# A change to a kernel

A Trainium2 kernel in raw Bass. Each change is traced through the code before it is run; then its result is given, and at the end why.

## The inputs

From the reference program:

~~~python
D_MODEL = 1024
BATCH = 1
SEQ = 1024
DEPTH = 2
DEC_BATCH = 8
DEC_SEQ = 8
PAST_LEN = 4096
PAGE_SIZE = 128
HEAD_DIM = 64
A_HEADS = 8
A_KV_HEADS = 2
A_GROUP = A_HEADS // A_KV_HEADS
A_WINDOW = 128
A_Q = A_HEADS * HEAD_DIM
A_KV = A_KV_HEADS * HEAD_DIM
B_WIDTH = D_MODEL // 2
CONV_WIDTH = 3
C_WIDTH = D_MODEL // 2
POOL_WINDOWS = (2, 4, 8, 16)
C_GROUPS = len(POOL_WINDOWS)
C_GROUP_WIDTH = C_WIDTH // C_GROUPS
POOL_MAX = max(POOL_WINDOWS)
D_HEADS = 8
D_QKV = D_HEADS * HEAD_DIM
D_BRANCHES = ((128, 1), (512, 4), (2048, 16))
D_WINDOW_MAX = max(w for w, _ in D_BRANCHES)
EVEN_IN = A_Q + 2 * A_KV + 3 * B_WIDTH
EVEN_MIX = A_Q + B_WIDTH
ODD_IN = C_WIDTH + 3 * D_QKV
ODD_MIX = C_WIDTH + D_QKV
D_MLP = 4 * D_MODEL
N_EVEN = (DEPTH + 1) // 2
N_ODD = DEPTH // 2
DEEPNORM_ALPHA = (2 * DEPTH) ** 0.25
DEEPNORM_BETA = (8 * DEPTH) ** -0.25
LN_EPS = 1e-5
kernel_name = "hybrid_swa_conv_pool_dilated_step"
~~~

The reference program's inputs, by name, type and shape:

~~~text
x_prompt: float32 [1, 1024, 1024]
x_sample: float32 [8, 8, 1024]
cache_a_k: float32 [1, 8, 128, 2, 64]
cache_a_v: float32 [1, 8, 128, 2, 64]
state_b_conv: float32 [1, 8, 2, 512]
state_c_pool: float32 [1, 8, 15, 512]
cache_d_k: float32 [1, 8, 2048, 8, 64]
cache_d_v: float32 [1, 8, 2048, 8, 64]
even_w_in: float32 [1, 1024, 2304]
even_b_in: float32 [1, 2304]
a_sinks: float32 [1, 8]
b_conv_w: float32 [1, 3, 512]
even_w_out: float32 [1, 1024, 1024]
even_b_out: float32 [1, 1024]
odd_w_in: float32 [1, 1024, 2048]
odd_b_in: float32 [1, 2048]
c_w_group: float32 [1, 4, 128, 128]
c_scale: float32 [1, 512]
odd_w_out: float32 [1, 1024, 1024]
odd_b_out: float32 [1, 1024]
mlp_w1: float32 [2, 1024, 4096]
mlp_w2: float32 [2, 4096, 1024]
ln1_g: float32 [2, 1024]
ln1_b: float32 [2, 1024]
ln2_g: float32 [2, 1024]
ln2_b: float32 [2, 1024]
~~~

## The kernel

This version passes the check below. Parts that the changes do not touch are left out, as marked.

~~~python
import numpy as np
import concourse.bass as bass
from concourse import mybir
from contextlib import ExitStack
P = 128
D_MODEL, SEQ, DEC_BATCH, DEC_SEQ = 1024, 1024, 8, 8
NS = DEC_BATCH * DEC_SEQ
NT = SEQ + NS
KC = D_MODEL // P
HD = 64
A_HEADS, A_WINDOW = 8, 128
B_WIDTH, CONV_W = 512, 3
# ... lines 13 to 34 left out
C_EBIN = 0
C_CONV = C_EBIN + EVEN_IN
C_EBOUT = C_CONV + CONV_W * 4
C_OBIN = C_EBOUT + KC
C_CSCALE = C_OBIN + ODD_IN
C_OBOUT = C_CSCALE + 4
# ... lines 41 to 47 left out
U_OOUT = U_OIN + 3 * ODD_IN + 12
H_UNITS = 12 * N_HB
XS_IN, XS_MIX0, XS_LN0, XS_LN1, XS_MIX1, XS_LN2 = 0, 3, 6, 30, 54, 57
XS_LN = (XS_LN0, XS_LN1, XS_LN2)
NB_D = 10
KEYS_D = NB_D * P + NS
# ... lines 54 to 59 stand in the diff
    return U_EIN + 12 * s + (8 + j + 1 if s < 4 else 4 + j + 1)
def build(nc, io):
    F32, F32R = mybir.dt.float32, mybir.dt.float32r
    ALU, ACT, AX = mybir.AluOpType, mybir.ActivationFunctionType, mybir.AxisListType
    ctx = ExitStack()
    with ctx:
        place = [nc.sbuf_base + (-nc.sbuf_base) % 64]
        def at(name, shape, dtype, offset):
            return nc.alloc_sbuf_tensor_at(name, shape, dtype, offset=offset)
        def room(nbytes):
            o = place[0]
            place[0] += -(-nbytes // 64) * 64
            return o
        def small(name, shape):
            n = 4
            for s in shape[1:]:
                n *= s
            return at(name, shape, F32, room(n))
        R = KC * NT * 4
        o_xr, o_hr, o_xs = room(R), room(R), room(2 * R)
        o_ws, o_wr, o_scr = room(NSLOT * 8192), room(NRAW * 4096), room(18432)
        X = at("X", [P, KC, NT], F32, o_xr)
        XS = at("XS", [P, 2, KC, NT], F32R, o_xs)
        HID = at("HID", [P, 2, 4, NT], F32R, o_hr)
        Y = at("Y", [P, KC, NT], F32, o_hr)
# ... lines 85 to 92 left out
        CB = at("CB", [P, 2 + SEQ], F32, q + 8960)
# ... lines 94 to 98 left out
        BAS = at("BAS", [P, 4, 192], F32, q + 30016)
# ... lines 100 to 103 left out
        BA = at("BA", [P, 2, 4, 256], F32, o_scr + 10240)
        VT0 = at("VT0", [P, 2, 384], F32, o_scr)
        KTD = at("KTD", [P, 4, NT], F32, o_xr)
        VD = at("VD", [P, 8, 512], F32, o_xr + R // 2)
        PA = at("PA", [P, 16 + SEQ], F32, o_scr)
        PB = at("PB", [P, 16 + SEQ], F32, o_scr + 4160)
        PO = at("PO", [P, NT], F32, o_scr + 8320)
        SA = at("SA", [P, DEC_BATCH, 23], F32, o_scr + 12672)
# ... lines 112 to 121 stand in the diff
        SMS = at("SMS", [P, KEYS_D], F32, o_scr)
        PTS = at("PTS", [P, NB_D + 1, P], F32, o_scr + 5376)
        BS = at("BS", [P, KEYS_D], F32, o_scr + 11008)
        BNEW = at("BNEW", [P, DEC_BATCH, NS], F32, o_scr + 16384)
        QBD = at("QBD", [P, 2, 4, 32], F32, o_xr + 33792)
        IDN = small("IDN", [P, P])
        COLS = small("COLS", [P, N_COLS])
        SINK = small("SINK", [P, 12])
        RC = small("RC", [P, 4, 16])
        CS = small("CS", [P, 4, DEC_BATCH, 2 + DEC_SEQ])
        BCO = small("BCO", [P, 4, 2])
        KN = small("KN", [NS, 512])
        VN = small("VN", [NS, 512])
        US = small("US", [P, 4, DEC_BATCH, POOL_HIST + DEC_SEQ])
        UO = small("UO", [P, 4, POOL_HIST])
        BNS = small("BNS", [P, 12])
        MV = small("MV", [P, 2])
        VE = small("VE", [P, 1])
        SD = small("SD", [P, 1])
        RS = small("RS", [P, 1])
        NW = small("NW", [P, 1])
        MX = small("MX", [P, 2, 4])
        MXS = small("MXS", [P, 3])
        NM = small("NM", [P, 2, 4])
        DS = small("DS", [P, 4])
# ... lines 147 to 153 stand in the diff
        def bank(b, n=512):
            return PS[:, b, 0:n]
        def sem(name):
            return ctx.enter_context(nc.semaphore(name))
        x_in = [sem(f"x_in{g}") for g in range(3)]
        xr_in = [[sem(f"xr{l}_in{g}") for g in range(3)] for l in range(2)]
# ... lines 160 to 176 left out
        sd_mm, sd_max, sd_exp, ptd_mm, ptd_evac = sem("sd_mm"), sem("sd_max"), sem("sd_exp"), sem("ptd_mm"), sem("ptd_evac")
        od_mm, od_evac = sem("od_mm"), sem("od_evac")
        ks_in, vs_in, bs_in = sem("ks_in"), sem("vs_in"), sem("bs_in")
        ktc_mm, ktc_evac, qbd_ready, ss_mm, ss_max, ss_exp = (
            sem("ktc_mm"), sem("ktc_evac"), sem("qbd_ready"), sem("ss_mm"), sem("ss_max"), sem("ss_exp"))
        pts_mm, pts_evac, os_mm, os_evac = sem("pts_mm"), sem("pts_evac"), sem("os_mm"), sem("os_evac")
        bco_ready, uo_ready, qbd_zero, po_ready = sem("bco_ready"), sem("uo_ready"), sem("qbd_zero"), sem("po_ready")
        ss_taken = sem("ss_taken")
        qp_zero, qp_ready, sd_prob = sem("qp_zero"), sem("qp_ready"), sem("sd_prob")
        os_scaled, ost_mm = sem("os_scaled"), sem("ost_mm")
        copied, stored_a, stored_d, stored_y = sem("copied"), sem("stored_a"), sem("stored_d"), sem("stored_y")
        def col(i, n=P):
            return COLS[0:n, i:i + 1]
        def tile_rows(t):
            return NS if t == N_TILES - 1 else P
        def job_a(n):
            qb, half = divmod(n, 2)
# ... lines 194 to 205 stand in the diff
        def _(sp):
            def weight(t, first=0):
                if t >= NRAW:
                    sp.wait_ge(w_split, t - NRAW + 1)
                sp.dma_start(WR[:, t % NRAW, :], io["w"][t, :, :]).then_inc(w_in[t % NRAW], 16)
            def weight_loop(i, t0, j):
# ... lines 212 to 225 left out
            sp.dma_start(io["a_k"][:, :], KTA[:, SEQ - A_WINDOW:SEQ]).then_inc(stored_a, 16)
# ... lines 227 to 250 left out
            for h in range(2):
                sp.dma_start(TH[:, h, :], io["th"][h, :, :]).then_inc(th_in[h], 16)
# ... lines 253 to 259 left out
            load_cache(KCD, "cache_d_k", 0, ks_in)
# ... lines 261 to 270 left out
            for c in range(4):
                sp.dma_start(io["d_k"][:, c, :], KTD[:, c, 0:SEQ]).then_inc(stored_d, 16)
# ... lines 273 to 280 left out
            for b in range(1, DEC_BATCH):
                sp.wait_ge(ktc_mm, 12 * b)
                load_cache(KCD, "cache_d_k", b, ks_in)
                h = b + 1
                if h < D_HEADS:
                    sp.wait_ge(sd_max, 8 * (h - 1))
                    sp.dma_start(TH[:, h % 2, :], io["th"][h, :, :]).then_inc(th_in[h % 2], 16)
# ... lines 288 to 309 left out
        def _(pool):
# ... lines 311 to 329 left out
            def mlp(l):
# ... lines 331 to 340 left out
                            pool.wait_ge(p_mm, 24 * i + (U_MLP[l] + 16 + 2 * (j - 4) + 2))
                        pool.wait_ge(w_in[raw], 64 * i + 16 * ((t0 + 4 + j) // NRAW + 1))
                        pool.nop(nofuse=True)
                        pool.tensor_copy(WS[:, slot, 0, :], WR[:, raw, :]).then_inc(w_hi, 1)
                        rest(slot, raw, 8 * i + (t0 + 4 + j + 1))
                for j in range(4):
# ... lines 347 to 353 stand in the diff
                pool.tensor_copy(QP[lo:lo + HD, h % 2, m % 2, :], Y[lo:lo + HD, 4 + h // 2, qb * P:qb * P + P])\
                    .then_inc(qp_ready, 1)
            mlp(0)
            for t in range(T_OIN, T_MLP[1]):
                if t == T_OOUT + 4:
                    pool.wait_ge(p_evac, U_OOUT)
                    pool.memset(QP[:, :, :, :], 0.0).then_inc(qp_zero, 1)
                    pool.wait_ge(qp_zero, 1)
                    for m in range(JOBS_D):
# ... lines 363 to 366 left out
                elif was < T_OOUT:
                    s, j = divmod(was - T_OIN, 4)
# ... lines 369 to 374 left out
        def _(act):
            act.dma_start(IDN[:, :], io["ident"][:, :]).then_inc(ident_in, 16)
# ... lines 377 to 379 left out
            act.dma_start(GW[:, :, :], io["gw"][:, :, :]).then_inc(cols_in, 16)
# ... lines 381 to 396 left out
            def ln_weave(l, phase, quarter):
                if 0 <= phase - 2 <= 2 and quarter < 2:
                    g = phase - 2
                    c0, gw = GROUP[g]
                    for k in range(4 * quarter, 4 * quarter + 4):
                        n = 24 * l + 8 * g + k
                        act.wait_ge(bt_mm, n + 1)
                        act.activation(X[:, k, c0:c0 + gw], bank(2 + n % 2, gw), ACT.Identity,
                                       scale=col(C_LNG + KC * l + k), bias=col(C_LNB + KC * l + k)).then_inc(b_evac, 1)
# ... lines 406 to 413 left out
            def v_evac(n, g, dst, last):
                act.wait_ge(vt_mm, n + 1)
                b = PS[:, 4 + n % 2, 0:384].rearrange("p (t f) -> p t f", t=3)
# ... lines 417 to 422 left out
            for h in range(2):
                act.wait_ge(kct_mm, h + 1)
                act.activation(KCT[:, 4 * h:4 * h + 4, :],
                               PS[:, 2 + h, :].rearrange("p (b f) -> p b f", b=4), ACT.Copy).then_inc(kct_evac, 1)
# ... lines 427 to 430 left out
            act.activation(KN[:, 0:P], PS[0:NS, 4, 0:P], ACT.Copy).then_inc(kn_evac, 1)
            def a_exp(n):
                w, nk, k0 = job_a(n)
                act.wait_ge(sa_max, n + 1)
                act.activation(ES[:, :], DS[:, :], ACT.Exp)
                for c in range(4):
                    ins = act.activation(SMA[:, c, 0:w], SMA[:, c, 0:w], ACT.Exp, bias=NM[:, 0, c:c + 1],
                                         accum_out=SUM[:, 0, c:c + 1])
                ins.then_inc(sa_exp, 1)
            def a_pt(n):
                w, nk, k0 = job_a(n)
                act.wait_ge(pta_mm, n + 1)
                src = PS[:, 2:4, :].rearrange("p a (b f) -> p (a b) f", f=P)
                if n < N_JOBS_A - 1:
                    act.activation(PTA[:, 0:4 * nk, :], src[:, 0:4 * nk, :], ACT.Copy).then_inc(pta_evac, 1)
# ... lines 446 to 448 left out
            def a_out(qb):
                act.wait_ge(ota_mm, qb + 1)
                act.activation(Y[:, 0:4, qb * P:qb * P + P], PS[:, 5, :].rearrange("p (c f) -> p c f", c=4),
# ... lines 452 to 457 left out
            for quad in range(2):
                act.wait_ge(ota_mm, 9)
                for bb in range(4):
                    b = 4 * quad + bb
                    ins = act.activation(Y[:, 0:4, SEQ + 8 * b:SEQ + 8 * b + 8],
                                         PS[:, 5, P * quad + 32 * bb:P * quad + 32 * bb + 32].rearrange("p (c i) -> p c i", c=4),
# ... lines 464 to 468 left out
            def hidden_super(l, i, weave, copy):
                for g, (c0, gw) in enumerate(GROUP):
                    for j in range(4):
# ... lines 472 to 474 left out
                        act.activation(RT[:, u % 2, 0:gw], bank(4 + u % 2, gw), ACT.Relu).then_inc(h_evac, 1)
# ... lines 476 to 506 left out
                for j in range(4):
                    ln_weave(1, 3 + g, j)
            for g in range(3):
                nt = 3 if g < 2 else 2
                for j in range(4):
                    v_evac(3 + 4 * g + j, g, VD[:, 3 * g:3 * g + nt, j * P:j * P + P], VN[0:NS, j * P:j * P + P])
# ... lines 513 to 521 stand in the diff
                act.activation(QBD[0:HD, s, :, 0:DEC_SEQ], Y[0:HD, 4:8, SEQ + 8 * b:SEQ + 8 * b + 8], ACT.Copy)
                act.activation(QBD[HD:P, s, :, DEC_SEQ:2 * DEC_SEQ], Y[HD:P, 4:8, SEQ + 8 * b:SEQ + 8 * b + 8],
                               ACT.Copy).then_inc(qbd_ready, 1)
# ... lines 525 to 531 stand in the diff
                ins.then_inc(pts_evac, 1)
            act.wait_ge(qbd_zero, 1)
            q_block_diag(0)
            d_exp(0)
            d_exp(1)
            for m in range(JOBS_D):
                b, step = divmod(m, PER_SEQ)
                for e, (k, nk) in enumerate(pieces_d(m)):
                    n = piece_base[m] + e
# ... lines 541 to 553 stand in the diff
                    act.wait_ge(ss_max, b + 1)
                    act.activation(SMS[:, :], SMS[:, :], ACT.Exp, bias=NM[:, 0, 1:2], accum_out=SUM[:, 0, 1:2])\
                       .then_inc(ss_exp, 1)
            s_pt(DEC_BATCH - 1, 2)
            act.wait_ge(od_evac, JOBS_D)
            act.wait_ge(os_evac, DEC_BATCH)
# ... lines 560 to 565 left out
        def _(dve):
            links = [0]
            def link(ins):
                links[0] += 1
                ins.then_inc(dve_link, 1)
                dve.wait_ge(dve_link, links[0])
# ... lines 572 to 576 left out
            def ln_weave(l, phase, quarter):
# ... lines 578 to 588 left out
                if 0 <= phase - 1 <= 2 and quarter > 0:
# ... lines 590 to 594 left out
                    link(dve.bn_stats(BNS[0:r, 6:12], FT[0:r, 512:1024]))
                    link(dve.bn_aggr(MV[0:r, :], BNS[0:r, :]))
                    dve.tensor_scalar(VE[0:r, :], MV[0:r, 1:2], EPS, None, ALU.add).then_inc(ve_ready, 1)
                    dve.wait_ge(std_ready, n + 1)
                    link(dve.reciprocal(RS[0:r, :], SD[0:r, :]))
                    link(dve.scalar_tensor_tensor(out=NW[0:r, :], in0=RS[0:r, :], scalar=VE[0:r, :], in1=RS[0:r, :],
                                                  op0=ALU.mult, op1=ALU.mult))
                    link(dve.tensor_scalar(NW[0:r, :], NW[0:r, :], -0.5, 1.5, ALU.mult, ALU.add))
                    link(dve.tensor_tensor(RS[0:r, :], RS[0:r, :], NW[0:r, :], ALU.mult))
# ... lines 604 to 607 left out
            def taken(u):
                return bank(6 + u % 2)
# ... lines 610 to 613 left out
            link(dve.memset(CB[:, 0:2], 0.0))
            def ein_evac(t, g, u):
                c0, gw = GROUP[g]
                ps = taken(u)[:, 0:gw]
                bias = col(C_EBIN + t)
                pw = gw - (NS if g == 2 else 0)
                dve.wait_ge(p_mm, u + 1)
                if t == 0:
                    dve.tensor_scalar(KTA[:, c0:c0 + gw], ps, bias, None, ALU.add).then_inc(p_evac, 1)
                elif t == 1:
                    if g >= 2:
                        dve.wait_ge(vt_mm, g - 1)
                    dve.tensor_scalar(VT0[:, g % 2, 0:gw], ps, bias, None, ALU.add).then_inc(p_evac, 1)
                elif t < 6:
                    dve.tensor_scalar(Y[:, t - 2, c0:c0 + gw], ps, bias, QSCALE, ALU.add, ALU.mult).then_inc(p_evac, 1)
                else:
                    j, kind = divmod(t - 6, 3)
                    if kind == 0:
                        dve.tensor_scalar(HT[:, c0:c0 + gw], ps, bias, None, ALU.add).then_inc(p_evac, 1)
                        dve.wait_ge(p_evac, u + 1)
                    elif kind == 1:
                        link(dve.scalar_tensor_tensor(out=CB[:, 2 + c0:2 + c0 + pw], in0=ps[:, 0:pw], scalar=bias,
                                                      in1=HT[:, c0:c0 + pw], op0=ALU.add, op1=ALU.mult))
                        parts = [(CV[:, c0:c0 + pw], [CB[:, c0 + i:c0 + i + pw] for i in range(CONV_W)])]
                        if g == 2:
                            link(dve.scalar_tensor_tensor(
                                out=CS[:, j, :, 2:], in0=ps[:, pw:gw].rearrange("p (b i) -> p b i", b=DEC_BATCH), scalar=bias,
                                in1=HT[:, SEQ:NT].rearrange("p (b i) -> p b i", b=DEC_BATCH), op0=ALU.add, op1=ALU.mult))
                            parts.append((CV[:, SEQ:NT].rearrange("p (b i) -> p b i", b=DEC_BATCH),
                                          [CS[:, j, :, i:i + DEC_SEQ] for i in range(CONV_W)]))
                            dve.tensor_copy(BCO[:, j, :], CB[:, SEQ:SEQ + 2]).then_inc(bco_ready, 1)
                        for out, taps in parts:
                            link(dve.tensor_scalar(out, taps[0], col(C_CONV + j), None, ALU.mult))
                            for i in (1, 2):
                                ins = dve.scalar_tensor_tensor(out=out, in0=taps[i], scalar=col(C_CONV + 4 * i + j),
                                                               in1=out, op0=ALU.mult, op1=ALU.add)
                                if i == 1 or out is not parts[-1][0]:
                                    link(ins)
                        ins.then_inc(p_evac, 1)
                        dve.wait_ge(p_evac, u + 1)
                    else:
                        dve.scalar_tensor_tensor(out=Y[:, 4 + j, c0:c0 + gw], in0=ps, scalar=bias,
                                                 in1=CV[:, c0:c0 + gw], op0=ALU.add, op1=ALU.mult).then_inc(p_evac, 1)
            def a_scores(n):
                w, nk, k0 = job_a(n)
# ... lines 659 to 666 left out
                s = PS[:, 0:2, :].rearrange("p a (b f) -> p (a b) f", f=256)
                for c in range(4):
                    bias = BAS[:, c, :] if sample else BA[:, half, c, 256 - w:256]
                    sink = SINK[:, 8 + c:9 + c] if sample else SINK[:, 4 * half + c:4 * half + c + 1]
                    ins = dve.tensor_tensor_reduce(out=SMA[:, c, 0:w], in0=s[:, c, 0:w], in1=bias, scale=1.0,
                                                   scalar=sink, op0=ALU.add, op1=ALU.max,
                                                   accum_out=MX[:, 0, c:c + 1])
                link(ins)
                link(dve.tensor_scalar(NM[:, 0, :], MX[:, 0, :], -1.0, None, ALU.mult))
                sinks = SINK[:, 8:12] if sample else SINK[:, 4 * half:4 * half + 4]
                dve.tensor_tensor(DS[:, :], sinks, NM[:, 0, :], ALU.add).then_inc(sa_max, 1)
            def a_output(n):
                dve.wait_ge(sa_exp, n + 1)
                link(dve.tensor_tensor(SUM[:, 0, :], SUM[:, 0, :], ES[:, :], ALU.add))
                link(dve.reciprocal(RD[:, 0, :], SUM[:, 0, :]))
                dve.wait_ge(oa_mm, n + 1)
                o = PS[:, 4, 0:256].rearrange("p (c f) -> p c f", c=4)
                half = n % 2
                if n < N_JOBS_A - 1:
                    dve.tensor_tensor(OTA[:, :, half * HD:half * HD + HD], o,
                                      RD[:, 0, :].unsqueeze(2).to_broadcast([P, 4, HD]), ALU.mult).then_inc(oa_evac, 1)
                else:
                    for h in range(2):
                        ins = dve.tensor_tensor(OTA[:, 0:2, h * HD:h * HD + HD], o[:, 2 * h:2 * h + 2, :],
                                                RD[:, 0, 2 * h:2 * h + 2].unsqueeze(2).to_broadcast([P, 2, HD]), ALU.mult)
                    ins.then_inc(oa_evac, 1)
            for s in range(4):
                for g in range(3):
                    for j in range(4):
                        u = 12 * s + 4 * g + j
                        ein_evac(4 * s + j, g, u)
                        if u == 23:
                            dve.wait_ge(p_evac, 24)
                            dve.tensor_copy(QS[:, :, :, :], Y[:, 0:4, SEQ:NT].rearrange("p c (b i) -> p b c i", b=DEC_BATCH))\
# ... lines 701 to 720 left out
            def out_super(l, s):
                base = U_EOUT if l == 0 else U_OOUT
                for g, (c0, gw) in enumerate(GROUP):
                    for j in range(4):
                        u = base + 12 * s + 4 * g + j
                        m = 4 * s + j
                        if s == 0 and j == 0:
                            dve.wait_ge(xr_in[l][g], 16)
                            if l == 0:
                                link(dve.tensor_scalar(X[:, :, c0:c0 + gw], X[:, :, c0:c0 + gw], ALPHA, None, ALU.mult))
                        dve.wait_ge(p_mm, u + 1)
                        bias = col((C_EBOUT if l == 0 else C_OBOUT) + m)
                        dve.scalar_tensor_tensor(out=X[:, m, c0:c0 + gw], in0=taken(u)[:, 0:gw], scalar=bias,
# ... lines 734 to 764 left out
            def oin_evac(s, g, j, u):
                c0, gw = GROUP[g]
                ps = taken(u)[:, 0:gw]
                bias = col(C_OBIN + 4 * s + j)
                dve.wait_ge(p_mm, u + 1)
                if s == 0:
                    dve.tensor_scalar(Y[:, 4 + j, c0:c0 + gw], ps, bias, QSCALE, ALU.add, ALU.mult).then_inc(p_evac, 1)
                elif s == 1:
                    if g == 2:
                        dve.tensor_scalar(US[:, j, :, POOL_HIST:],
                                          ps[:, gw - NS:gw].rearrange("p (b i) -> p b i", b=DEC_BATCH), bias, None, ALU.add)
                        gw -= NS
                    dve.tensor_scalar(Y[:, j, c0:c0 + gw], ps[:, 0:gw], bias, None, ALU.add).then_inc(p_evac, 1)
                elif s == 2:
                    if g == 0 and j == 0:
                        dve.wait_ge(spilled, 48)
                    dve.tensor_scalar(KTD[:, j, c0:c0 + gw], ps, bias, None, ALU.add).then_inc(p_evac, 1)
                else:
                    dve.tensor_scalar(VT1[:, (4 * g + j) % 2, 0:gw], ps, bias, None, ALU.add).then_inc(p_evac, 1)
            def pooled(c):
# ... lines 785 to 787 left out
                u, src, dst, step = Y[:, c, 0:SEQ], PA, PB, 2
                dve.tensor_copy(UO[:, c, :], Y[:, c, SEQ - POOL_HIST:SEQ]).then_inc(uo_ready, 1)
                dve.tensor_copy(PA[:, 16:17], u[:, 0:1])
                link(dve.tensor_tensor(PA[:, 17:16 + SEQ], u[:, 1:SEQ], u[:, 0:SEQ - 1], ALU.add))
                while step < w:
                    link(dve.tensor_tensor(dst[:, 16:16 + SEQ], src[:, 16:16 + SEQ], src[:, 16 - step:16 - step + SEQ], ALU.add))
                    src, dst, step = dst, src, 2 * step
                link(dve.scalar_tensor_tensor(out=PO[:, 0:SEQ], in0=src[:, 16:16 + SEQ], scalar=1.0 / w, in1=u,
                                              op0=ALU.mult, op1=ALU.subtract))
                link(dve.tensor_tensor(PO[:, 0:16], src[:, 16:32], RC[:, c, :], ALU.mult))
                link(dve.tensor_tensor(PO[:, 0:16], PO[:, 0:16], u[:, 0:16], ALU.subtract))
                us, src, dst, step, lo = US[:, c, :, :], SA, SB, 2, 1
                link(dve.tensor_tensor(SA[:, :, 1:], us[:, :, 1:], us[:, :, :-1], ALU.add))
                while step < w:
                    lo += step
                    link(dve.tensor_tensor(dst[:, :, lo:], src[:, :, lo:], src[:, :, lo - step:23 - step], ALU.add))
                    src, dst, step = dst, src, 2 * step
                dve.scalar_tensor_tensor(out=PO[:, SEQ:NT].rearrange("p (b i) -> p b i", b=DEC_BATCH),
# ... lines 806 to 819 left out
            link(dve.memset(PB[:, 0:16], 0.0))
            for g in range(3):
                for j in range(4):
                    oin_evac(3, g, j, U_OIN + 36 + 7 * g + j)
                    if j == 1:
                        pooled(g)
                group_evac(g, U_OIN + 36 + 7 * g + 4)
# ... lines 827 to 852 stand in the diff
            def s_take(b, p):
                if p < 12:
                    e, c = divmod(p, 4)
# ... lines 856 to 862 stand in the diff
                k0, k1 = 512 * e, min(512 * e + 512, KEYS_D)
                if e == 2:
                    link(dve.tensor_copy(BS[:, NB_D * P:], BNEW[:, b, :]))
                dve.wait_ge(ss_mm, 3 * b + e + 1)
                dve.tensor_tensor_reduce(out=SMS[:, k0:k1], in0=bank(6, k1 - k0), in1=BS[:, k0:k1], scale=1.0,
                                         scalar=MXS[:, e - 1:e] if e else NEG, op0=ALU.add, op1=ALU.max,
                                         accum_out=MXS[:, e:e + 1]).then_inc(ss_taken, 1)
                dve.wait_ge(ss_taken, 3 * b + e + 1)
                if e == 2:
                    dve.tensor_scalar(NM[:, 0, 1:2], MXS[:, 2:3], -1.0, None, ALU.mult).then_inc(ss_max, 1)
            def s_scale(b):
                dve.wait_ge(ss_exp, b + 1)
                link(dve.reciprocal(RD[:, 0, 1:2], SUM[:, 0, 1:2]))
                dve.wait_ge(os_mm, b + 1)
                dve.tensor_scalar(OS[:, :], PS[:, 5, P:2 * P], RD[:, 0, 1:2], None, ALU.mult).then_inc(os_scaled, 1)
            def s_output(b):
                dve.wait_ge(ost_mm, b + 1)
                o = PS[:, 5, P:2 * P].rearrange("p (c r) -> p c r", c=4)
                dve.tensor_copy(Y[0:HD, 4:8, SEQ + 8 * b:SEQ + 8 * b + 8], o[0:HD, :, 0:DEC_SEQ])
                dve.tensor_copy(Y[HD:P, 4:8, SEQ + 8 * b:SEQ + 8 * b + 8], o[HD:P, :, DEC_SEQ:2 * DEC_SEQ]).then_inc(os_evac, 1)
            dve.memset(QBD[:, :, :, :], 0.0).then_inc(qbd_zero, 1)
            d_scores(0)
            d_scores(1)
            d_norm(0)
            dve.wait_ge(bs_in, 32)
# ... lines 888 to 908 stand in the diff
            for s in range(2):
                out_super(1, s)
            mlp(1)
            for phase in (3, 4):
                for j in range(4):
                    ln_weave(3, phase, j)
        @block.tensor
        def _(pe):
            def product(out, slot, off, nk, src, g, done):
                c0, gw = GROUP[g]
                n = 0
                for k in range(nk):
                    for a, b in ((0, 0), (1, 0), (0, 1)):
                        last = pe.matmul(out[:, 0:gw], WS[:, slot, a, (off + k) * P:(off + k + 1) * P],
                                         src[:, b, k, c0:c0 + gw], start=(n == 0), stop=(n == 3 * nk - 1))
                        n += 1
                last.then_inc(done, 1)
            def unit(u, t, g):
# ... lines 927 to 930 left out
                product(bank(6 + u % 2), t % NSLOT, 0, KC, XS, g, p_mm)
            def ln_weave(l, phase, quarter, group_done):
                if 0 <= phase - 2 <= 2 and quarter < 2:
                    g = phase - 2
                    for k in range(4 * quarter, 4 * quarter + 4):
# ... lines 936 to 940 left out
                        for tt in range(3):
                            r = tile_rows(3 * g + tt)
                            last = pe.transpose(PS[:, 2 + n % 2, tt * P:tt * P + r], ZN[0:r, tt, k * P:k * P + P],
                                                IDN[0:r, 0:r])
                        last.then_inc(bt_mm, 1)
                if 0 <= phase - 1 <= 2 and quarter > 0:
# ... lines 947 to 953 left out
                    for k in range(KC):
                        last = pe.transpose(FT[0:r, k * P:k * P + P], X[:, k, t * P:t * P + r], IDN[:, :])
                    last.then_inc(ft_mm, 1)
            def v_transpose(n, src, gw):
                if n >= 2:
                    pe.wait_ge(vt_evac, n - 1)
                for tt in range(3):
                    r = min(P, gw - tt * P)
                    last = pe.transpose(PS[0:r, 4 + n % 2, tt * P:tt * P + P], src[:, tt * P:tt * P + r], IDN[:, :])
# ... lines 963 to 965 left out
            for h in range(2):
                for b in range(4):
                    last = pe.transpose(PS[:, 2 + h, b * P:b * P + P], KCA[:, 4 * h + b, :], IDN[:, :])
# ... lines 969 to 979 left out
            pe.transpose(PS[0:NS, 4, 0:P], KTA[:, SEQ:NT], IDN[:, :]).then_inc(kn_mm, 1)
            def a_scores(n):
                w, nk, k0 = job_a(n)
                qb, half = divmod(n, 2)
# ... lines 984 to 988 left out
                s = PS[:, 0:2, :].rearrange("p a (b f) -> p (a b) f", f=256)
                if n < N_JOBS_A - 1:
                    for c in range(4):
                        last = pe.matmul(s[:, c, 0:w], Y[lo:lo + HD, c, qb * P:qb * P + P],
                                         KTA[lo:lo + HD, k0:k0 + w], start=True, stop=True)
                else:
                    pe.wait_ge(kct_evac, 2)
                    pe.wait_ge(qs_ready, 1)
                    for half in range(2):
                        lo = half * HD
                        for b in range(DEC_BATCH):
# ... lines 1000 to 1003 left out
                            last = pe.matmul(o[:, P:192], q, KTA[lo:lo + HD, SEQ:NT], start=True, stop=True)
                last.then_inc(sa_mm, 1)
            def a_transpose(n):
                w, nk, k0 = job_a(n)
# ... lines 1008 to 1010 left out
                o = PS[:, 2:4, :].rearrange("p a (b f) -> p (a b) f", f=P)
                if n < N_JOBS_A - 1:
                    for c in range(4):
                        for kb in range(nk):
                            last = pe.transpose(o[:, nk * c + kb, :], SMA[:, c, kb * P:kb * P + P], IDN[:, :])
                else:
                    for i in range(4):
                        pe.transpose(o[:, i, :], SMA[:, i, 0:P], IDN[:, :])
                        last = pe.transpose(o[0:NS, 4 + i, :], SMA[:, i, P:192], IDN[:, :])
                last.then_inc(pta_mm, 1)
            def a_values(n):
                w, nk, k0 = job_a(n)
                qb, half = divmod(n, 2)
# ... lines 1024 to 1028 left out
                o = PS[:, 4, 0:256].rearrange("p (c f) -> p c f", c=4)
                if n < N_JOBS_A - 1:
                    for c in range(4):
                        for kb in range(nk):
                            last = pe.matmul(o[:, c, :], PTA[:, nk * c + kb, :],
                                             VA[:, k0 // P + kb, half * HD:half * HD + HD],
                                             start=(kb == 0), stop=(kb == nk - 1))
# ... lines 1036 to 1046 left out
            def a_out(qb):
                pe.wait_ge(oa_evac, 2 * qb + 2)
                if qb:
                    pe.wait_ge(ota_evac, qb)
                for c in range(4):
                    last = pe.transpose(PS[:, 5, c * P:c * P + P], OTA[:, c, :], IDN[:, :])
# ... lines 1053 to 1078 left out
            for quad in range(2):
                last = pe.transpose(PS[:, 5, quad * P:quad * P + P], OTA[:, quad, :], IDN[:, :])
# ... lines 1081 to 1092 left out
            def hidden_super(l, i, weave, done):
                t0 = T_MLP[l]
                for g in range(3):
                    if weave is not None:
                        pe.wait_ge(x_split, XS_LN[2 * l] + 8 * (g + 1))
                    for j in range(4):
# ... lines 1099 to 1104 left out
                        product(bank(4 + u % 2), (t0 + j) % NSLOT, 0, KC, XS, g, h_mm)
                        if weave is not None and g < 2:
                            ln_weave(weave, 3 + g, j, done)
            def down_super(l, i, weave):
                t0 = T_MLP[l] + 4
                done = [U_MLP[l] + 24 * (N_HB - 1) + 8 * g + 8 for g in range(3)]
                for g in range(3):
                    pe.wait_ge(hid_ready, 12 * i + (H_UNITS * l + 4 * g + 4))
                    for j in range(4):
                        if g == 0:
                            pe.wait_ge(w_split, 8 * i + (t0 + j + 1))
                        for mm in range(2):
                            v = 8 * g + 2 * j + mm
                            pe.wait_ge(p_evac, 24 * i + (U_MLP[l] + v - 1))
                            product(bank(6 + v % 2), (t0 + j) % NSLOT, 4 * mm, 4, HID, g, p_mm)
# ... lines 1120 to 1130 left out
            def group_product(c, u0):
                pe.wait_ge(po_ready, c + 1)
                for g, (c0, gw) in enumerate(GROUP):
                    pe.wait_ge(p_evac, u0 + g - 1)
                    pe.matmul(bank(6 + (u0 + g) % 2, gw), GW[:, c, :], PO[:, c0:c0 + gw],
                              start=True, stop=True).then_inc(p_mm, 1)
            for s in range(4):
                for g in range(3):
                    if s == 0:
                        pe.wait_ge(x_split, XS_LN1 + 8 * (g + 1))
                    for j in range(4):
# ... lines 1142 to 1145 left out
                        if s == 3 and n:
                            pg, pj = divmod(n - 1, 4)
# ... lines 1148 to 1151 left out
                if s == 2:
                    pe.wait_ge(p_evac, U_OIN + 36)
                    pe.wait_ge(b_evac, 48)
                    for c in range(4):
                        last = pe.transpose(PS[0:NS, 3, c * P:c * P + P], KTD[:, c, SEQ:NT], IDN[:, :])
                    last.then_inc(kn_mm, 1)
            pe.wait_ge(p_evac, U_OIN + 54)
# ... lines 1159 to 1172 stand in the diff
                pe.wait_ge(sd_prob, m + 1)
                for e, (k, nk) in enumerate(pieces_d(m)):
                    if e != part:
                        continue
                    n = piece_base[m] + e
# ... lines 1178 to 1191 stand in the diff
                for kb in range(qb + 1):
                    last = pe.matmul(PS[lo:lo + HD, 5, 0:P], VD[:, kb, h * HD:h * HD + HD], PTD[:, m % 2, kb, :],
                                     start=(kb == 0), stop=(kb == qb))
                last.then_inc(od_mm, 1)
            def s_keys(b, p):
# ... lines 1197 to 1208 stand in the diff
                n = 12 * b + p
                pe.wait_ge(ktc_evac, n + 1)
                if p == 0:
                    pe.wait_ge(qbd_ready, b + 1)
                if c == 0 and 3 * b + e:
                    pe.wait_ge(ss_taken, 3 * b + e)
                if p == 0 and b:
                    pe.wait_ge(pts_evac, 3 * b)
                rows = slice(32 * c, 32 * c + 32)
                kw = PIECES_S[e] * P
                last = pe.matmul(PS[rows, 6, 0:kw], QBD[:, b % 2, c, :], KTC[:, n % 4, 0:kw], start=True, stop=True)
                if e == 2:
                    last = pe.matmul(PS[rows, 6, kw:kw + NS], QBD[:, b % 2, c, :], KTD[:, c, SEQ:NT], start=True, stop=True)
                if c == 3:
                    last.then_inc(ss_mm, 1)
            def s_step(b, p):
                if p < 12:
                    s_keys(b, p)
                if p:
                    s_scores(b, p - 1)
# ... lines 1229 to 1240 stand in the diff
                if e == 2:
                    last = pe.transpose(PS[0:NS, o, 2 * P:3 * P], SMS[:, NB_D * P:], IDN[:, :])
                last.then_inc(pts_mm, 1)
            def s_values(b, c):
# ... lines 1245 to 1251 stand in the diff
                last = pe.matmul(PS[rows, 5, P:2 * P], PTS[0:NS, NB_D, rows], VN[:, c * P:c * P + P], start=False, stop=True)
                if c == 3:
# ... lines 1254 to 1259 stand in the diff
            pe.wait_ge(vt_evac, 15)
            d_scores(0)
            d_scores(1)
# ... lines 1263 to 1287 stand in the diff
            s_output(DEC_BATCH - 1)
            pe.wait_ge(os_evac, DEC_BATCH)
            done = mlp(1, out_projection(1, T_OOUT, U_OOUT, XS_MIX1))
            for phase in (3, 4):
                for j in range(4):
                    ln_weave(3, phase, j, done)
# ... lines 1294 to 1298 left out
def tables():
# ... lines 1300 to 1308 left out
    for half in range(2):
        s = sl[4 * half + c][:, None]
        for quad in range(2):
            dist = A_WINDOW + i[:, None] - p[None, :]
            old = np.where((dist >= 0) & (dist <= A_WINDOW), -s * dist, NEG)
            nb, ni = np.arange(NS)[None, :] // 8, np.arange(NS)[None, :] % 8
            ok = (nb == 4 * quad + bb[:, None]) & (ni <= i[:, None])
            sets.append(np.concatenate([old, np.where(ok, -s * (i[:, None] - ni), NEG)], 1))
    t["bas"] = np.stack(sets, 1)
    dist = SEQ - P + p[:, None] - np.arange(SEQ)[None, :]
# ... lines 1319 to 1329 left out
    nb, ni = np.arange(NS)[None, :] // 8, np.arange(NS)[None, :] % 8
    d = i[:, None] - ni
    t["bnew"] = np.stack([np.where(live, np.where(nb == b, -s * d + dilated(d), NEG), 0) for b in range(DEC_BATCH)], 1)
# ... lines 1333 to 1335 left out
def kernel(x_prompt, x_sample, cache_a_k, cache_a_v, state_b_conv, state_c_pool, cache_d_k, cache_d_v,
# ... lines 1337 to 1381 left out
    outs = dict(y=(P, KC, NT), a_k=(P, A_WINDOW), a_v=(A_WINDOW, P), b_c=(P, 4, 2), c_p=(P, 4, POOL_HIST),
                d_k=(P, 4, SEQ), d_v=(SEQ, 512), a_ks=(B, A_WINDOW, P), a_vs=(B, A_WINDOW, P),
# ... lines 1384 to 1395 left out
    return (y[:SEQ].reshape(1, SEQ, D_MODEL), y[SEQ:].reshape(B, DEC_SEQ, D_MODEL),
            r["a_k"].T.reshape(1, 1, A_WINDOW, 2, HD), r["a_v"].reshape(1, 1, A_WINDOW, 2, HD),
            tokens(r["b_c"]).reshape(1, 1, 2, B_WIDTH), tokens(r["c_p"]).reshape(1, 1, POOL_HIST, 512),
            tokens(r["d_k"]).reshape(1, 1, SEQ, 8, HD), r["d_v"].reshape(1, 1, SEQ, 8, HD),
# ... lines 1400 to 1403 left out
~~~

## The check

Each version is built for the chip and then run in the instruction-level simulator with its race detector on. The run must end, and the outputs must be finite and agree with the reference within bounds. A version can fail by a data race, a semaphore race, a deadlock, NaN or inf, wrong values, a read of memory that it has not written, or a refusal by the build. The simulator fills memory that was never written with NaN and refuses most reads of bytes that still belong to an earlier tile.

## Change 1, to the kernel above

~~~diff
--- before.py
+++ after.py
@@ -54,6 +54,7 @@
 COPY_PARTS = 12
 JOBS_D = 8 * D_HEADS
 PER_SEQ = JOBS_D // DEC_BATCH
+QB_ORDER = (7, 0, 6, 1, 5, 2, 4, 3)
 N_JOBS_A = 17
 def unit_done_ein(t):
     s, j = divmod(t, 4)
@@ -112,10 +113,8 @@
         SB = at("SB", [P, DEC_BATCH, 23], F32, o_scr + 13408)
         VT1 = at("VT1", [P, 2, 384], F32, o_scr + 14144)
         TH = at("TH", [P, 2, SEQ], F32, o_xs)
-        SMD = at("SMD", [P, 2, SEQ], F32, o_xs + 8192)
-        PTD = at("PTD", [P, 2, 8, P], F32, o_xs + 16384)
-        QP = at("QP", [P, 2, 2, P], F32, o_xs + 24576)
-        OS = at("OS", [P, P], F32, o_xs + 26624)
+        SMD = at("SMD", [P, 3, SEQ], F32, o_xs + 8192)
+        PTD = at("PTD", [P, 2, 8, P], F32, o_xs + 20480)
         KCD = at("KCD", [P, NB_D, 512], F32, o_xs + 28672)
         VCD = at("VCD", [P, NB_D, 512], F32, o_xs + 49152)
         KTC = at("KTC", [P, 4, 512], F32, o_wr)
@@ -147,7 +146,10 @@
         ES = small("ES", [P, 4])
         SUM = small("SUM", [P, 2, 4])
         RD = small("RD", [P, 2, 4])
-        GW = small("GW", [P, 4, P])
+        o_gw = room(2048)
+        GW = at("GW", [P, 4, P], F32, o_gw)
+        QP = at("QP", [P, 2, 2, P], F32, o_gw)
+        OS = small("OS", [P, P])
         assert place[0] <= nc.sbuf_top, (place[0], nc.sbuf_top)
         PS = ctx.enter_context(nc.psum_tensor("PS", [P, 8, 512], F32))
         FT = PS[:, 0:2, :].rearrange("p a b -> p (a b)")
@@ -194,12 +196,19 @@
             if n == N_JOBS_A - 1:
                 return 192, 2, 0
             return (P, 1, 0) if qb == 0 else (2 * P, 2, (qb - 1) * P)
+        def job_d(m):
+            return m // PER_SEQ, QB_ORDER[m % PER_SEQ]
         def pieces_d(m):
-            nk = m % 8 + 1
+            nk = job_d(m)[1] + 1
             return [(k, min(4, nk - k)) for k in range(0, nk, 4)]
         piece_base = [0]
         for m in range(64):
             piece_base.append(piece_base[-1] + len(pieces_d(m)))
+        def scores_bank(m):
+            return 2 * (m % 2)
+        def keys_bank(n):
+            return 3 + 4 * (n % 2)
+        PT_BANK_S = (3, 7, 6)
         PIECES_S = (4, 4, 2)
         block = ctx.enter_context(nc.Block())
         @block.sync
@@ -347,7 +356,7 @@
                     pool.wait_ge(h_mm, H_UNITS * (l + 1) - 4 + j + 1)
                     one(t0 + 60 + j)
             def q_pad(m):
-                h, qb = divmod(m, 8)
+                h, qb = job_d(m)
                 lo = (h % 2) * HD
                 if m >= 2:
                     pool.wait_ge(sd_mm, m - 1)
@@ -513,9 +522,9 @@
             act.wait_ge(kn_mm, 2)
             act.activation(KN[:, :], PS[0:NS, 3, :], ACT.Copy).then_inc(kn_evac, 1)
             def d_exp(m):
-                w = P * (m % 8 + 1)
+                w = P * (job_d(m)[1] + 1)
                 act.wait_ge(sd_max, m + 1)
-                act.activation(SMD[:, m % 2, 0:w], SMD[:, m % 2, 0:w], ACT.Exp, bias=NM[:, m % 2, 0:1],
+                act.activation(SMD[:, m % 3, 0:w], SMD[:, m % 3, 0:w], ACT.Exp, bias=NM[:, m % 2, 0:1],
                                accum_out=SUM[:, m % 2, 0:1]).then_inc(sd_exp, 1)
             def q_block_diag(b):
                 s = b % 2
@@ -525,7 +534,7 @@
             def s_pt(b, e):
                 nb = PIECES_S[e]
                 act.wait_ge(pts_mm, 3 * b + e + 1)
-                pb = PS[:, 6 if e else 7, :].rearrange("p (b f) -> p b f", f=P)
+                pb = PS[:, PT_BANK_S[e], :].rearrange("p (b f) -> p b f", f=P)
                 ins = act.activation(PTS[:, 4 * e:4 * e + nb, :], pb[:, 0:nb, :], ACT.Copy)
                 if e == 2:
                     ins = act.activation(PTS[0:NS, NB_D, :], pb[0:NS, 2, :], ACT.Copy)
@@ -541,13 +550,13 @@
                     act.wait_ge(ptd_mm, n + 1)
                     act.activation(PTD[:, m % 2, k:k + nk, :], PS[:, 4, 0:nk * P].rearrange("p (b f) -> p b f", f=P),
                                    ACT.Copy).then_inc(ptd_evac, 1)
-                if step == 7:
-                    s_pt(b, 0)
-                    s_pt(b, 1)
                 if step == 0 and b:
                     s_pt(b - 1, 2)
                 if m + 2 < JOBS_D:
                     d_exp(m + 2)
+                if step == 7:
+                    s_pt(b, 0)
+                    s_pt(b, 1)
                 if step == 5 and b + 1 < DEC_BATCH:
                     q_block_diag(b + 1)
                 if step == 6:
@@ -827,26 +836,26 @@
             pooled(3)
             group_evac(3, U_OIN + 57)
             def d_scores(m):
-                h, qb = divmod(m, 8)
+                h, qb = job_d(m)
                 w = P * (qb + 1)
-                if qb == 0:
+                if m % PER_SEQ == 0:
                     dve.wait_ge(th_in[h % 2], 16 * (h // 2 + 1))
-                if m >= 2:
-                    dve.wait_ge(ptd_mm, piece_base[m - 2] + len(pieces_d(m - 2)))
+                if m >= 3:
+                    dve.wait_ge(ptd_mm, piece_base[m - 2])
                 dve.wait_ge(sd_mm, m + 1)
-                s = PS[:, 2 * (m % 2):2 * (m % 2) + 2, :].rearrange("p a b -> p (a b)")
-                link(dve.tensor_tensor_reduce(out=SMD[:, m % 2, 0:w], in0=s[:, 0:w], in1=TH[:, h % 2, SEQ - w:SEQ],
+                s = PS[:, scores_bank(m):scores_bank(m) + 2, :].rearrange("p a b -> p (a b)")
+                link(dve.tensor_tensor_reduce(out=SMD[:, m % 3, 0:w], in0=s[:, 0:w], in1=TH[:, h % 2, SEQ - w:SEQ],
                                               scale=1.0, scalar=NEG, op0=ALU.add, op1=ALU.max,
                                               accum_out=MX[:, m % 2, 0:1]))
                 dve.tensor_scalar(NM[:, m % 2, 0:1], MX[:, m % 2, 0:1], -1.0, None, ALU.mult).then_inc(sd_max, 1)
             def d_norm(m):
-                w = P * (m % 8 + 1)
+                w = P * (job_d(m)[1] + 1)
                 dve.wait_ge(sd_exp, m + 1)
                 link(dve.reciprocal(RD[:, m % 2, 0:1], SUM[:, m % 2, 0:1]))
-                dve.tensor_scalar(SMD[:, m % 2, 0:w], SMD[:, m % 2, 0:w], RD[:, m % 2, 0:1], None,
+                dve.tensor_scalar(SMD[:, m % 3, 0:w], SMD[:, m % 3, 0:w], RD[:, m % 2, 0:1], None,
                                   ALU.mult).then_inc(sd_prob, 1)
             def d_output(m):
-                h, qb = divmod(m, 8)
+                h, qb = job_d(m)
                 lo = (h % 2) * HD
                 dve.wait_ge(od_mm, m + 1)
                 dve.tensor_copy(Y[lo:lo + HD, 4 + h // 2, qb * P:qb * P + P], PS[lo:lo + HD, 5, 0:P]).then_inc(od_evac, 1)
@@ -856,7 +865,7 @@
                     n = 12 * b + p
                     nb = PIECES_S[e]
                     dve.wait_ge(ktc_mm, n + 1)
-                    dve.tensor_copy(KTC[:, n % 4, 0:nb * P], bank(7, nb * P)).then_inc(ktc_evac, 1)
+                    dve.tensor_copy(KTC[:, n % 4, 0:nb * P], bank(keys_bank(n), nb * P)).then_inc(ktc_evac, 1)
                 if p and p % 4 == 0:
                     s_scores(b, p // 4 - 1)
             def s_scores(b, e):
@@ -888,21 +897,21 @@
             dve.wait_ge(w_split, T_OOUT + 4)
             for m in range(JOBS_D):
                 b, step = divmod(m, PER_SEQ)
-                if step <= 6:
+                if m:
+                    d_output(m - 1)
+                if step < 6:
                     s_take(b, 2 * step)
                 if m + 1 < JOBS_D:
                     d_norm(m + 1)
-                if step >= 4 and m + 2 < JOBS_D:
+                if step == 4 and b:
+                    s_scale(b - 1)
+                if step == 5 and b:
+                    s_output(b - 1)
+                if m + 2 < JOBS_D:
                     d_scores(m + 2)
-                if step < 6:
-                    s_take(b, 2 * step + 1)
-                d_output(m)
-                if step == 3 and b:
-                    s_scale(b - 1)
-                if step < 4 and m + 2 < JOBS_D:
-                    d_scores(m + 2)
-                if step == 4 and b:
-                    s_output(b - 1)
+                if step <= 6:
+                    s_take(b, min(2 * step + 1, 12))
+            d_output(JOBS_D - 1)
             s_scale(DEC_BATCH - 1)
             s_output(DEC_BATCH - 1)
             split_low(2, Y)
@@ -1159,14 +1168,14 @@
             v_transpose(14, VT1[:, 1, :], GROUP[2][1])
             group_product(3, U_OIN + 57)
             def d_scores(m):
-                h, qb = divmod(m, 8)
+                h, qb = job_d(m)
                 w = P * (qb + 1)
                 pe.wait_ge(qp_ready, m + 1)
                 if m >= 2:
                     pe.wait_ge(sd_max, m - 1)
                 for k0 in range(0, w, 512):
                     kw = min(512, w - k0)
-                    last = pe.matmul(bank(2 * (m % 2) + k0 // 512, kw), QP[:, h % 2, m % 2, :],
+                    last = pe.matmul(bank(scores_bank(m) + k0 // 512, kw), QP[:, h % 2, m % 2, :],
                                      KTD[:, h // 2, k0:k0 + kw], start=True, stop=True)
                 last.then_inc(sd_mm, 1)
             def d_transpose(m, part):
@@ -1178,14 +1187,16 @@
                     if n:
                         pe.wait_ge(ptd_evac, n)
                     for kb in range(nk):
-                        last = pe.transpose(PS[:, 4, kb * P:kb * P + P], SMD[:, m % 2, (k + kb) * P:(k + kb + 1) * P],
+                        last = pe.transpose(PS[:, 4, kb * P:kb * P + P], SMD[:, m % 3, (k + kb) * P:(k + kb + 1) * P],
                                             IDN[:, :])
                     last.then_inc(ptd_mm, 1)
             def d_values(m):
-                h, qb = divmod(m, 8)
+                h, qb = job_d(m)
                 pe.wait_ge(ptd_evac, piece_base[m] + len(pieces_d(m)))
                 if m:
                     pe.wait_ge(od_evac, m)
+                if m % PER_SEQ == 4 and m > PER_SEQ:
+                    pe.wait_ge(os_scaled, m // PER_SEQ)
                 if m % PER_SEQ == 5 and m > PER_SEQ:
                     pe.wait_ge(os_evac, m // PER_SEQ)
                 lo = (h % 2) * HD
@@ -1197,12 +1208,12 @@
                 e, c = divmod(p, 4)
                 if p == 0:
                     pe.wait_ge(ks_in, 80 * (b + 1))
-                    if b:
-                        pe.wait_ge(pts_evac, 3 * b - 2)
-                if 12 * b + p:
-                    pe.wait_ge(ktc_evac, 12 * b + p)
+                if b and p < 2:
+                    pe.wait_ge(pts_evac, 3 * b - 2 + p)
+                if 12 * b + p >= 2:
+                    pe.wait_ge(ktc_evac, 12 * b + p - 1)
                 for i in range(PIECES_S[e]):
-                    last = pe.transpose(PS[:, 7, i * P:i * P + P], KCD[:, 4 * e + i, c * P:c * P + P], IDN[:, :])
+                    last = pe.transpose(PS[:, keys_bank(12 * b + p), i * P:i * P + P], KCD[:, 4 * e + i, c * P:c * P + P], IDN[:, :])
                 last.then_inc(ktc_mm, 1)
             def s_scores(b, p):
                 e, c = divmod(p, 4)
@@ -1229,12 +1240,9 @@
             def s_transpose(b, e):
                 if e == 0:
                     pe.wait_ge(ss_exp, b + 1)
-                    pe.wait_ge(ktc_evac, 12 * b + 12)
-                elif e == 1:
-                    pe.wait_ge(ss_taken, 3 * b + 3)
-                else:
-                    pe.wait_ge(pts_evac, 3 * b + 2)
-                o = 6 if e else 7
+                pe.wait_ge(ktc_evac, 12 * b + 12)
+                pe.wait_ge(ss_taken, 3 * b + 3)
+                o = PT_BANK_S[e]
                 for i in range(PIECES_S[e]):
                     last = pe.transpose(PS[:, o, i * P:i * P + P], SMS[:, (4 * e + i) * P:(4 * e + i + 1) * P],
                                         IDN[:, :])
@@ -1245,7 +1253,7 @@
                 if c == 0:
                     pe.wait_ge(pts_evac, 3 * b + 3)
                     pe.wait_ge(vs_in, 80 * (b + 1))
-                pe.wait_ge(od_evac, min(JOBS_D, PER_SEQ * (b + 1) + c))
+                pe.wait_ge(od_evac, min(JOBS_D, PER_SEQ * (b + 1) + 1 + c))
                 rows = slice(32 * c, 32 * c + 32)
                 for i in range(NB_D):
                     pe.matmul(PS[rows, 5, P:2 * P], PTS[:, i, rows], VCD[:, i, c * P:c * P + P], start=(i == 0), stop=False)
@@ -1254,6 +1262,7 @@
                     last.then_inc(os_mm, 1)
             def s_output(b):
                 pe.wait_ge(os_scaled, b + 1)
+                pe.wait_ge(od_evac, min(JOBS_D, PER_SEQ * (b + 1) + 5))
                 pe.transpose(PS[:, 5, P:2 * P], OS[:, :], IDN[:, :]).then_inc(ost_mm, 1)
             pe.wait_ge(p_evac, U_OOUT)
             pe.wait_ge(kn_evac, 2)
@@ -1263,25 +1272,27 @@
             for m in range(JOBS_D):
                 b, step = divmod(m, PER_SEQ)
                 d_transpose(m, 0)
+                if m:
+                    d_values(m - 1)
                 if step == 0 and b:
                     s_transpose(b - 1, 2)
                 if step < 6:
                     s_step(b, 2 * step)
+                if 1 <= step <= 4 and b:
+                    s_values(b - 1, step - 1)
+                elif step == 5 and b:
+                    s_output(b - 1)
+                d_transpose(m, 1)
                 if m + 2 < JOBS_D:
                     d_scores(m + 2)
-                if step == 6:
-                    s_step(b, 12)
-                d_transpose(m, 1)
-                if step < 4 and b:
-                    s_values(b - 1, step)
                 if step < 6:
                     s_step(b, 2 * step + 1)
-                elif step == 7:
+                elif step == 6:
+                    s_step(b, 12)
+                else:
                     s_transpose(b, 0)
                     s_transpose(b, 1)
-                if step == 4 and b:
-                    s_output(b - 1)
-                d_values(m)
+            d_values(JOBS_D - 1)
             s_transpose(DEC_BATCH - 1, 2)
             for c in range(4):
                 s_values(DEC_BATCH - 1, c)
~~~

### Trace

1. Diff in order.
- `QB_ORDER` is new, and `job_d(m)` replaces `divmod(m, 8)`.
- SMD becomes 3 slots (o_xs+8192), PTD moves to o_xs+20480, QP aliases GW at `o_gw`, and OS becomes a separate 512-byte small.
- `scores_bank`, `keys_bank` and `PT_BANK_S = (3, 7, 6)` rename PSUM banks.
- Pool: `q_pad` index. Activation: SMD slot, bank of `s_pt`, and `d_exp(m + 2)` before `s_pt(b, 0)`.
- DVE: slots, the `ptd_mm` wait, and a new loop order with `d_output(m - 1)` first.
- PE: waits on `os_scaled`, `pts_evac`, `ktc_evac`, `od_evac`, and a new loop order with `d_values(m - 1)`.

2. Space. SMD takes 3*4096 = 12288, so it ends at 20480. PTD takes 8192 and ends at 28672, exactly where KCD starts. QP is 2*2*128*4 = 2048 bytes, equal to `room(2048)`. The total grows by 512 bytes; slot counts and the q area are left out, so the sum cannot be formed, and the top is asserted.

3. Does the QP memset hit GW while `group_product` reads it? Pool waits `p_evac, U_OOUT`. With ODD_IN = 16 (4 sets of 4), U_OOUT is U_OIN+60, and the last GW units are U_OIN+57..59. Their evacuation follows their matmuls, so GW is dead. `cols_in` is long past by then. QP is fully zeroed before `q_pad`.

4. Scores banks. Even m take qb 7, 6, 5, 4 and use banks 0 and 1. Odd m take 0, 1, 2, 3, w at most 512, so only bank 2. DVE slices `s[:, 0:w]`, hence bank 3 is never touched by scores. PE job m waits `sd_max, m - 1`, the read of job m-2. QP slot m%2 is rewritten after `sd_mm, m - 1`, which covers job m-2.

5. SMD slot m%3. DVE `d_scores(m)` waits `ptd_mm, piece_base[m - 2]`, which is every piece of jobs up to m-3. For m = 3 that is base[1] = 2, job 0's two pieces; for m = 63, base[61], through job 60. Correct count. NM and SUM still have two slots: DVE runs `d_norm(m+1)` (waits `sd_exp, m+2`) before `d_scores(m+2)`, so exp(m) has read NM slot m%2. SUM slot m%2 is rewritten by exp(m+2), which waits for `sd_max` issued after the linked reciprocal of `d_norm(m)`. RD slot m%2: `d_norm(m+1)` rewrites what the scaling of m-1 read; `d_output(m-1)` has waited `od_mm`, and that PE product depends on `sd_prob` of m-1. Ordered.

6. PTD. PE issues transpose(m,0), then values(m-1). PTD slot m%2 was last read by values(m-2), issued in iteration m-1 before transpose(m,0). The Trainium skill's TensorE page says MATMULs start and complete in program order, so Activation's `ptd_mm` wait implies those reads are over. Bank 4 is protected by `ptd_evac, n`.

7. Banks 3 and 7, keys. n even goes to 3, odd to 7. For n >= 2 the wait `ktc_evac, n - 1` covers evacuation of n-2. At b >= 1, p = 0 waits pts_evac 3b-2 (piece 0 of b-1, bank 3) and p = 1 waits 3b-1 (piece 1, bank 7). n = 0 uses bank 3 after `kn_evac, 2`; n = 1 uses bank 7 after `p_evac, U_OOUT`. KTC slot n%4: keys(n) is issued after scores(n-2), so `ktc_mm` covers the old reader n-4.

8. `s_transpose` lost `pts_evac, 3b+2`. That wait served bank 6 shared by pieces 1 and 2. Now piece 1 is in 7 and piece 2 in 6. All three wait `ktc_evac, 12b+12` and `ss_taken, 3b+3`, so 3, 7 and 6 are drained. Scores(b,0) waits `pts_evac, 3b` before reusing bank 6. PTS overwrite at step 7 follows `s_values(b-1)` at steps 1 to 4 in PE order.

9. Bank 5, b = 1. At m = 9..12, `s_values(0, c)` waits od_evac 9+c, so the read of job m-1 is finished. After c = 3, DVE `s_scale(0)` reads bank 5; the next PE write is values(12), in iteration 13, which waits `os_scaled, 1`. Then `s_output(0)` waits os_scaled 1 and od_evac 13, past `d_output(12)`. DVE reads the result, and values(13) waits `os_evac, 1`. No PE write overlaps a DVE read. Each start flag opens a group that finishes before the next function touches that quadrant.

10. Can the new order deadlock? At m = 12 DVE does output(11), take(1,8), norm(13), then waits os_mm 1. PE needs od_evac 12 (given), and take(1,7) from iteration 11. Scores(1,7), which take(1,8) requires, precede `s_values`. At m = 13 DVE does output(12); PE values(12) needs os_scaled 1, already given. PE scores(1,9) needs take(1,9), issued at the end of iteration 12. PE `s_output(0)` then precedes scores(15), matching DVE's order.

11. Ends of a batch. Step 6: `min(13, 12)` calls take(b,12) once, after `d_scores`; PE `s_step(b, 12)` also follows its `d_scores`. Step 7: Activation runs exp(m+2), whose PE product precedes `s_transpose(b,0)`, then both `s_pt`. Step 0: Activation takes both pieces of m, while PE has only `s_step(b,0)` between them, needing pts_evac 3b-2, already met. Scores(b,0), needing 3b, come after transpose(m,1). No cycle.

12. Tail. PE values(63), transpose(7,2), values with od_evac min(64, ...) = 64, output with 64. DVE output(63), scale(7), output(7). The orders match. Piece e=2 of batch 7 is served by `s_pt(DEC_BATCH - 1, 2)`. Activation later waits od_evac 64 and os_evac 8.

13. TH. `h = b + 1` is loaded after sd_max 8(h-1), all eight jobs of h-2 in any qb order; DVE waits at `m % PER_SEQ == 0`. Each head visits all eight qb once, so Y blocks are read by `q_pad` before their own output overwrites them. The waits for VCD and the X reload are left out.

14. Forecast. No printed line leaves a hazard or a cycle. The riskiest new access is keys in bank 3 beside the score jobs; it is closed by odd jobs having w <= 512 and by `ktc_evac, 12 * b + p - 1` with `pts_evac, 3 * b - 2 + p`. The remaining risk is in unprinted waits and the 512 extra bytes. A pass is expected.

Verdict before the run: it passes the check (chance of passing: 90 in 100).

### Result

The version passed the check.

## Why change 1 passed

A near version failed with a data race:

~~~text
PsumBankConflict: PSUM bank conflict (core 0): DVE READ(PS) and the earlier PE WRITE(PS) both use PSUM bank 5, partitions 64-95, and nothing orders them: the earlier instruction is PE instruction #8708 and engine DVE is only synchronized with PE instructions through #8703.
Prior Instruction I-12324 :  PE Matmult wait:S[os_scaled]>=1 out=[dt.float32@PS_set+2688:[[4096, 128], [1, 128]]] in=[dt.float32@IDN_92_set:[[128, 128], [1, 128]], dt.float32@OS_117_set:[[128, 128], [1, 128]]] start_tensor_calc=True stop_tensor_calc=True is_transpose=True tile_size=(128, 128) tile_position=(0, 0)  update:S[ost_mm]++1
[cut]
~~~

From that version to this one:

~~~diff
--- before.py
+++ after.py
@@ -900,5 +900,5 @@
                 if m:
                     d_output(m - 1)
-                if step <= 6:
+                if step < 6:
                     s_take(b, 2 * step)
                 if m + 1 < JOBS_D:
@@ -910,6 +910,6 @@
                 if m + 2 < JOBS_D:
                     d_scores(m + 2)
-                if step < 6:
-                    s_take(b, 2 * step + 1)
+                if step <= 6:
+                    s_take(b, min(2 * step + 1, 12))
             d_output(JOBS_D - 1)
             s_scale(DEC_BATCH - 1)
@@ -1263,4 +1263,5 @@
             def s_output(b):
                 pe.wait_ge(os_scaled, b + 1)
+                pe.wait_ge(od_evac, min(JOBS_D, PER_SEQ * (b + 1) + 5))
                 pe.transpose(PS[:, 5, P:2 * P], OS[:, :], IDN[:, :]).then_inc(ost_mm, 1)
             pe.wait_ge(p_evac, U_OOUT)
~~~

PSUM bank 5 is shared by the head products (`PS[lo:lo + HD, 5, 0:P]`) and the sample output (`PS[:, 5, P:2 * P]`). The change issues `d_values(m - 1)` one iteration late. In iteration 13 PE therefore runs `d_values(12)` and then `s_output(0)`, while DVE may still be reading job 12 in `d_output(12)`. `os_scaled` reaches 1 from `s_scale(0)` in DVE iteration 12, before that read, so it cannot order the transpose.

The added `pe.wait_ge(od_evac, min(JOBS_D, PER_SEQ * (b + 1) + 5))` is 13 for b = 0, which only `d_output(12)` completes.

The near version lacks this line. Its message blames the PE transpose with `wait:S[os_scaled]>=1` and `update:S[ost_mm]++1`, which is `s_output(0)`, against a DVE read of bank 5, partitions 64-95. Job 12 is head 1, so lo = 64; the read is likely `d_output(12)`.

In the old kernel `s_scale(b - 1)` followed `d_output(m)` for m = 11, and `d_values(12)` came after `s_output(0)`, so `os_scaled` was enough.

The deciding rule is that two engines on one bank and quadrant need an order, disjoint columns included. The message shows the checker enforces it, and the Trainium skill's PSUM page says the chip raises `PSUM_COLLISION`. The two `s_take` hunks only move a call on DVE; their separate effect is not run.

The trace in hindsight. The forecast was right. Step 9 decided it: `os_scaled` 1, `od_evac` 13 and `os_evac` 1 recount correctly, and it names `d_output(12)` as the read protected. One step is false. Step 11 says "PE has only `s_step(b,0)` between them"; for b >= 1 PE has `d_values(m - 1)`, `s_transpose(b - 1, 2)` and `s_step(b, 0)` between the two pieces. None of these waits on a later Activation step, so the conclusion stands. Step 14 ranks bank 3 as riskiest, while the near run failed in bank 5, which step 9 had closed. Steps 2 and 13 left space and unprinted waits for VCD and X open, and step 3 took `cols_in` on trust; the pass settles these for the build and simulator only.

To carry over. When a product is issued one iteration later and shares a PSUM bank with another result, recount for each later PE write to that bank whether its wait includes the last DVE read, even in other columns; a semaphore that covered it in the old order may now be raised before that read.
